# A change to a kernel

A Trainium2 kernel in Tile. Each change is traced through the code before it is run; then its result is given, and at the end why.

## The inputs

From the reference program:

~~~python
D_MODEL = 1024
BATCH = 1
SEQ = 256
DEPTH = 2
N_META = 16
MIX_WIDTH = D_MODEL
HEAD_DIM = 64
SB_WIDTH = MIX_WIDTH // 4
SB_HEADS = SB_WIDTH // HEAD_DIM
SB_BLOCK = 128
DN_WIDTH = MIX_WIDTH // 4
DN_HEADS = DN_WIDTH // HEAD_DIM
DN_CONV = 4
DN_CHUNK = 64
S5_WIDTH = MIX_WIDTH - SB_WIDTH - DN_WIDTH
S5_GROUP = 16
S5_GROUPS = S5_WIDTH // S5_GROUP
S5_STATE = 64
D_FF = ((8 * D_MODEL // 3 + 127) // 128) * 128
IN_SPLITS = (SB_WIDTH, SB_WIDTH, SB_WIDTH, 3 * DN_WIDTH, DN_WIDTH, DN_HEADS, DN_HEADS, S5_WIDTH)
IN_WIDTH = sum(IN_SPLITS)
EPS = 1e-6
kernel_name = 'hymba_sb_deltanet_s5_macaron'
_first_inputs = setup_inputs
_narrow_inputs = setup_inputs
~~~

The reference program's inputs, by name, type and shape:

~~~text
x: float32 [1, 256, 1024]
meta_tokens: float32 [16, 1024]
ffn1_norm: float32 [2, 1024]
ffn1_w_gate: float32 [2, 1024, 2816]
ffn1_w_up: float32 [2, 1024, 2816]
ffn1_w_down: float32 [2, 2816, 1024]
mix_norm: float32 [2, 1024]
w_in: float32 [2, 1024, 2312]
sb_out_norm: float32 [2, 64]
dn_conv_w: float32 [2, 4, 768]
dn_a_log: float32 [2, 4]
dn_dt_bias: float32 [2, 4]
dn_out_norm: float32 [2, 64]
s5_a_re: float32 [2, 32, 64]
s5_a_im: float32 [2, 32, 64]
s5_log_dt: float32 [2, 32]
s5_b_re: float32 [2, 32, 64, 16]
s5_b_im: float32 [2, 32, 64, 16]
s5_c_re: float32 [2, 32, 16, 64]
s5_c_im: float32 [2, 32, 16, 64]
s5_d: float32 [2, 512]
s5_w_glu: float32 [2, 512, 512]
s5_b_glu: float32 [2, 512]
s5_out_norm: float32 [2, 512]
w_out: float32 [2, 1024, 1024]
ffn2_norm: float32 [2, 1024]
ffn2_w_gate: float32 [2, 1024, 2816]
ffn2_w_up: float32 [2, 1024, 2816]
ffn2_w_down: float32 [2, 2816, 1024]
final_norm: float32 [1024]
~~~

## The kernel

This version passes the check below. Parts that the changes do not touch are left out, as marked.

~~~python
import math
from contextlib import ExitStack
import concourse.bass as bass
import concourse.tile as tile
from concourse import mybir
from concourse._compat import with_exitstack
F32 = mybir.dt.float32
F32R = mybir.dt.float32r
BF16 = mybir.dt.bfloat16
I32 = mybir.dt.int32
AF = mybir.ActivationFunctionType
ALU = mybir.AluOpType
AX = mybir.AxisListType
PSUM = bass.MemoryType.PSUM
P = 128
NMETA = 16
SEQ = 256
T = NMETA + SEQ
TP = 288
D = 1024
NB = D // P
F = 2816
NF = F // P
INW = 2312
DEPTH = 2
NQ = 16
NCH = T // 4
EPS = 1e-6
MAGIC = 12582912.0
TWO_PI = 6.283185
NEG = -1e30
TOK = ((0, 128), (128, 128), (256, 16))
SET_SILU = "silu_and_others"
SET_LNEXP = "natural_log_exp_and_others"
SET_GELU = "gelu_apprx_tanh_and_others"
def bc(ap, axis, n):
    return ap.unsqueeze(axis).to_broadcast([*ap.shape[:axis], n, *ap.shape[axis:]])
def f32(ap):
    return ap.bitcast(F32)
class Trunk:
    def __init__(self, ctx, tc, a, out):
        self.ctx, self.tc, self.nc, self.a, self.out = ctx, tc, tc.nc, a, out
        pool = lambda n, b, **k: ctx.enter_context(tc.tile_pool(name=n, bufs=b, **k))
# ... lines 44 to 48 left out
        self.ps = pool("ps", 1, space=PSUM)
# ... lines 50 to 53 left out
        self.blocks = (0, 4)
    def psum(self, tag, nm):
        return self.ps.tile([P, 512], F32, tag=tag, name=nm, bufs={"g": 3, "d": 3, "s": 2}[tag])
    def order(self, after, before):
        self.tc.add_manual_dep(
            after, before.name,
            mybir.DependencyInfo(mybir.DependencyClass.NoSync, mybir.DependencyReason.DATA),
            reason="activation tables",
        )
    def phase(self, name):
        i = self.nc.scalar.preload_act_table_set(name)
        i = getattr(i, "ins", i)
        for p in self.since:
            self.order(i, p)
        if not self.since and self.load_ins is not None:
            self.order(i, self.load_ins)
        self.since = []
        self.load_ins = i
    def act(self, out, in_, func, **k):
        i = self.nc.scalar.activation(out, in_, func, **k)
        i = getattr(i, "ins", i)
        if self.load_ins is not None:
            self.order(i, self.load_ins)
        self.since.append(i)
    def rsqrt(self, R, ms, t):
        V = self.nc.vector
        V.tensor_scalar(R.bitcast(I32), ms.bitcast(I32), 1, None, op0=ALU.logical_shift_right)
        V.tensor_scalar(R.bitcast(I32), R.bitcast(I32), -1, 0x5F3759DF, op0=ALU.mult, op1=ALU.add)
        for _ in range(3):
            V.tensor_tensor(t, R, R, op=ALU.mult)
            V.scalar_tensor_tensor(t, t, -0.5, ms, op0=ALU.mult, op1=ALU.mult)
            V.scalar_tensor_tensor(R, t, 1.5, R, op0=ALU.add, op1=ALU.mult)
    def weights(self, src, kn, cols, lo_engine=None):
        nc = self.nc
        n = kn * cols
        view = lambda t: t[:, :n].rearrange("p (k f) -> p k f", k=kn)
        r = self.raw.tile([P, 1056], F32, tag="raw", name="raw")
        for s, c0, c1 in src if isinstance(src, list) else [(src, 0, cols)]:
            nc.sync.dma_start(view(r)[:, :, c0:c1], s.rearrange("(k p) f -> p k f", p=P))
        h = self.wsp.tile([P, 1056], F32R, tag="wh", name="wh")
        l = self.wsp.tile([P, 1056], F32R, tag="wl", name="wl")
        nc.scalar.activation(h[:, :n], r[:, :n], AF.Copy)
        if lo_engine is None:
            self.nw += 1
            lo_engine = nc.gpsimd if self.lo_pool and self.nw % self.lo_pool == 0 else nc.vector
        lo_engine.tensor_tensor(l[:, :n], r[:, :n], f32(h[:, :n]), op=ALU.subtract)
        return view(h), view(l)
    def mm3(self, p, wh, wl, xh, xl, first, last):
        mm = self.nc.tensor.matmul
        mm(p, wh, xh, start=first, stop=False)
        mm(p, wh, xl, start=False, stop=False)
        mm(p, wl, xh, start=False, stop=last)
    def project_g(self, src, cols, tags, t0=0, blocks=None):
        blocks = blocks or self.blocks
        nb = (cols + P - 1) // P
        ps = [self.psum(tags[i % len(tags)], "proj") for i in range(nb)]
        for k0 in blocks:
            rows = slice(k0 * P, k0 * P + 512)
            s = [(w[rows], c0, c1) for w, c0, c1 in src] if isinstance(src, list) else src[rows]
            h, l = self.weights(s, 4, cols)
            for j in range(nb):
                w = min(P, cols - j * P)
                for k in range(4):
                    self.mm3(ps[j][:w, :T - t0], h[:, k, j * P:j * P + w], l[:, k, j * P:j * P + w],
                             self.xh[:, k0 + k, t0:], self.xl[:, k0 + k, t0:],
                             k0 == blocks[0] and k == 0, k0 == blocks[-1] and k == 3)
            if k0 != blocks[-1]:
                yield
        return ps
    def project(self, *args):
        g = self.project_g(*args)
        while True:
            try:
                next(g)
            except StopIteration as e:
                return e.value
    def masks(self):
        nc, c = self.nc, self.const
        V, G, PE = nc.vector, nc.gpsimd, nc.tensor
        mk = lambda nm, sh=[P, P], d=F32: c.tile(sh, d, name=nm)
        with self.tc.tile_pool(name="mk", bufs=1) as t:
            it = lambda nm: t.tile([P, P], I32, name=nm)
            ft = lambda nm: t.tile([P, P], F32, name=nm)
# ... lines 137 to 151 left out
            EQ = {}
# ... lines 153 to 163 left out
            self.triIc, self.m8c, idc = mk("triIc", [P, 32]), mk("m8c", [P, 32]), t.tile([P, 32], F32, name="idc")
# ... lines 165 to 189 left out
    def load_params(self, t):
        nc, a, c = self.nc, self.a, self.const
        q = nc.scalar
        prm = t.tile([P, P], F32, name="prm0")
# ... lines 194 to 208 left out
        self.prm = c.tile([P, row], F32, name="prm")
# ... lines 210 to 214 left out
        self.s5g = g("s5_out_norm", pat="p (l b) -> p l b", l=DEPTH)
        self.bglu = g("s5_b_glu", pat="p (l b) -> p l b", l=DEPTH)
        self.cw = g("dn_conv_w", pat="p (l k b) -> p l k b", l=DEPTH, k=4)
        self.dng = g("dn_out_norm", pat="p (l b) -> p l b", l=DEPTH)
        self.sbg = g("sb_out_norm", pat="p (l b) -> p l b", l=DEPTH)
    def finish_params(self, t):
        nc, a, c = self.nc, self.a, self.const
        V, PE = nc.vector, nc.tensor
        r = t.tile([1, 2, DEPTH, 4], F32, name="rowp")
        q = t.tile([4, 2, DEPTH], F32, name="colp")
# ... lines 225 to 228 left out
        sel = t.tile([4, P], F32, name="sel32")
# ... lines 230 to 233 left out
        gp = c.tile([P, 2, DEPTH, 9], F32, name="gatep")
        pv = p[:, :16].rearrange("p (i l h) -> p i l h", i=2, l=DEPTH)
# ... lines 236 to 241 left out
        V.tensor_scalar(self.bglu, self.bglu, 0.5, None, op0=ALU.mult)
    def load_x(self):
        nc = self.nc
        self.xT = self.res.tile([P, NB, T], F32, name="xT")
        self.xh = self.res.tile([P, NB, T], F32R, name="xh")
        self.xl = self.res.tile([P, NB, T], F32R, name="xl")
        with self.tc.tile_pool(name="xin", bufs=1) as xp:
            ts = []
            for i, (src, s0, t0, n) in enumerate((("x", 0, 16, 128), ("x", 128, 144, 128), ("meta_tokens", 0, 0, 16))):
                t = xp.tile([P, D], F32, name=f"xin{i}")
# ... lines 252 to 260 left out
    def first_weights(self):
        pass
    def norm_begin(self, gain):
        self.gt = gain
        self.acc = None
    def norm_block(self, b, t0=0):
        nc = self.nc
        x = self.xT[:, b, t0:]
        nc.scalar.activation(self.xh[:, b, t0:], x, AF.Copy, scale=self.gt[:, b:b + 1])
        nc.vector.scalar_tensor_tensor(self.xl[:, b, t0:], x, self.gt[:, b:b + 1], f32(self.xh[:, b, t0:]),
                                       op0=ALU.mult, op1=ALU.subtract)
        sq = self.small.tile([P, T], F32, tag="sq", name="sq", bufs=2)
        nc.scalar.activation(sq[:, t0:], x, AF.Square)
        if self.acc is None:
            self.acc = sq
        else:
            acc = self.small.tile([P, T], F32, tag="acc", name="acc", bufs=2)
            nc.gpsimd.tensor_tensor(acc[:, t0:], self.acc[:, t0:], sq[:, t0:], op=ALU.add)
            self.acc = acc
    def rms(self, acc, n, t0, out):
        nc = self.nc
        V, PE = nc.vector, nc.tensor
        w = (T - t0) // 4
        p = self.psum("s", "pms")
        for c in range(4):
            PE.matmul(p[:w, c:c + 1], acc[:, t0 + c * w:t0 + c * w + w], self.ones[:, 0:1], start=True, stop=True)
        tl = lambda nm: self.small.tile([P, 4], F32, tag=nm, name=nm, bufs=2)[:w]
        ms, R, nw = tl("rms"), tl("rR"), tl("rn")
        V.tensor_scalar(ms, p[:w, :4], 1.0 / n, EPS, op0=ALU.mult, op1=ALU.add)
        self.rsqrt(R, ms, nw)
        p = self.psum("s", "pR")
        for c in range(4):
            PE.matmul(p[:, t0 + c * w:t0 + c * w + w], R[:, c:c + 1].to_broadcast([w, P]), self.ident[:w, :w], start=True, stop=True)
        nc.scalar.activation(out[:, t0:], p[:, t0:T], AF.Copy)
    def norm_end(self, t0=0):
        self.R = self.small.tile([P, T], F32, tag="R", name="R", bufs=1)
        self.rms(self.acc, D, t0, self.R)
    def ffn(self, which, l, nxt):
        nc, a = self.nc, self.a
        V, G, PE = nc.vector, nc.gpsimd, nc.tensor
# ... lines 301 to 303 left out
        N = T - t0
        self.norm_end(t0)
        R = self.R[:, t0:]
        with ExitStack() as es:
            hp = es.enter_context(self.tc.tile_pool(name="ffn", bufs=1))
            hh = hp.tile([P, NF, T], F32R, name="hh")
            hl = hp.tile([P, NF, T], F32R, name="hl")
# ... lines 311 to 315 left out
            for c in range(F // 256):
                cs = slice(c * 256, c * 256 + 256)
                pg = self.project(wg[:, cs], 256, ("g",), t0)
                pu = self.project(wu[:, cs], 256, ("d",), t0)
                for j in range(2):
                    f = c * 2 + j
                    g1 = hp.tile([P, T], F32, tag="g1", name="g1", bufs=2)[:, :N]
                    V.tensor_tensor(g1, pg[j][:, :N], R, op=ALU.mult)
                    self.act(g1, g1, AF.Silu)
                    G.tensor_tensor(g1, g1, R, op=ALU.mult)
                    h = hp.tile([P, T], F32, tag="h", name="h", bufs=2)[:, :N]
                    V.tensor_tensor(h, pu[j][:, :N], g1, op=ALU.mult)
                    nc.scalar.activation(hh[:, f, :N], h, AF.Copy)
                    G.tensor_tensor(hl[:, f, :N], h, f32(hh[:, f, :N]), op=ALU.subtract)
                next(side, None)
            for _ in side:
                pass
            if last:
                self.down_last(wd, hh, hl, hp)
                return
            self.norm_begin(nxt)
            for c in range(4):
# ... lines 338 to 353 left out
    def tokens_out(self, tmp):
        nc = self.nc
        self.gfin = tmp.tile([P, D], F32, name="gfin")
        nc.scalar.dma_start(self.gfin, self.a["final_norm"].unsqueeze(0).to_broadcast([P, D]))
        self.xtok = [tmp.tile([P, D], F32, name=f"xtok{i}") for i in range(2)]
# ... lines 359 to 368 left out
    def down_last(self, wd, hh, hl, tmp):
        nc = self.nc
        V, A, PE = nc.vector, nc.scalar, nc.tensor
# ... lines 372 to 380 left out
        for i in range(2):
            ss = tmp.tile([P, 2], F32, tag="ss", name="ss", bufs=2)
            ms, R, nw = (tmp.tile([P, 1], F32, tag=f"f{n}", name=f"f{n}", bufs=2) for n in ("ms", "R", "nw"))
            x = self.xtok[i]
            for e in range(2):
                es = slice(e * 512, e * 512 + 512)
                V.scalar_tensor_tensor(x[:, es], pd[i][e], 0.5, x[:, es], op0=ALU.mult, op1=ALU.add)
                j = tmp.tile([P, 512], F32, tag="junk", name="junk", bufs=1)
# ... lines 389 to 396 left out
    def exp_acc(self, o, x, shape, nm, pool):
        V = self.nc.vector
        t = lambda n, d=F32: pool.tile(shape, d, tag=f"ea{nm}{n}", name=f"ea{n}", bufs=1)
# ... lines 400 to 402 left out
        V.tensor_scalar(k, k, MAGIC, None, op0=ALU.subtract)
# ... lines 404 to 410 left out
        V.tensor_scalar(k, k, 127.0, 8388608.0, op0=ALU.add, op1=ALU.mult)
        V.tensor_copy(ki, k)
        V.tensor_tensor(o, pl, ki.bitcast(F32), op=ALU.mult)
    def s5_alloc(self):
        c, G = self.const, self.nc.gpsimd
        self.W1 = [c.tile([P, NQ, P], F32, name=f"W1{i}") for i in range(2)]
        self.W2 = [c.tile([P, NQ, 4, 2, 16], F32, name=f"W2{i}") for i in range(2)]
        self.M0 = c.tile([P, NQ, P], F32, name="M0")
        for t in self.W2:
            G.memset(t, 0.0)
        self.cs = c.tile([P, NQ, NCH], F32, name="cs")
        self.sn = c.tile([P, NQ, NCH], F32, name="sn")
        self.dec = c.tile([P, NQ], F32, name="dec")
    def s5_tables(self, l, tmp):
        nc, a = self.nc, self.a
        V, G, PE = nc.vector, nc.gpsimd, nc.tensor
        G.memset(self.M0, 0.0)
        def small(nm):
            return tmp.tile([P, NQ], F32, tag=f"s_{nm}", name=nm, bufs=1)
        def tt(o, x, y, op, e=V):
            e.tensor_tensor(o, x, y, op=op)
            return o
        def frac(o, src, t):
            V.tensor_scalar(t, src, MAGIC, MAGIC, op0=ALU.add, op1=ALU.subtract)
            tt(o, src, t, ALU.subtract)
            V.tensor_scalar(o, o, 0.5, -0.5, op0=ALU.min, op1=ALU.max)
            return o
        pin = tmp.tile([NQ, 3, P], F32, name="pin")
        nc.sync.dma_start(pin[:, 0, :], a["s5_a_re"][l].rearrange("(q g) p -> q (g p)", g=2))
        nc.sync.dma_start(pin[:, 1, :], a["s5_a_im"][l].rearrange("(q g) p -> q (g p)", g=2))
        ld = tmp.tile([NQ, 2], F32, name="ld")
# ... lines 442 to 447 left out
        prm = tmp.tile([P, 3, NQ], F32, name="prm")
# ... lines 449 to 456 left out
        V.tensor_scalar(q4, r, 0.25, None, op0=ALU.add)
        frac(rc, q4, t)
        sth, cth, sh = small("sth"), small("cth"), small("sh")
        self.act(sth, r, AF.Sin, scale=TWO_PI)
        self.act(cth, rc, AF.Sin, scale=TWO_PI)
        self.act(sh, r, AF.Sin, scale=TWO_PI / 2)
        ex = small("ex")
        self.exp_acc(ex, x, [P, NQ], "x", tmp)
        V.tensor_scalar(ex, ex, 1.0, None, op0=ALU.subtract)
        xc, po = small("xc"), small("po")
# ... lines 467 to 473 left out
        mk = tmp.tile([P, NQ], I32, name="mk")
# ... lines 475 to 477 left out
        V.tensor_scalar(e1, em, 1.0, None, op0=ALU.add)
# ... lines 479 to 481 left out
        pw = tmp.tile([P, 2, 5, NQ], F32, name="pw")
# ... lines 483 to 511 left out
        V.tensor_scalar(q4, r, 4.0, None, op0=ALU.mult)
        frac(r4, q4, t)
        V.tensor_scalar(r4h, r4, 6144.0, 6144.0, op0=ALU.add, op1=ALU.subtract)
        tt(r4l, r4, r4h, ALU.subtract)
        for q0 in range(0, NQ, 4):
            qs = slice(q0, q0 + 4)
            ph = tmp.tile([P, 4, NCH], F32, tag="ph", name="ph", bufs=2)
            p2 = tmp.tile([P, 4, NCH], F32, tag="ph2", name="ph2", bufs=2)
            G.tensor_tensor(ph, bc(r4h[:, qs], 2, NCH), bc(self.io, 1, 4), op=ALU.mult)
            frac(ph, ph, p2)
            G.tensor_tensor(p2, bc(r4l[:, qs], 2, NCH), bc(self.io, 1, 4), op=ALU.mult)
            G.tensor_tensor(ph, ph, p2, op=ALU.add)
            frac(ph, ph, p2)
            self.act(self.sn[:, qs], ph, AF.Sin, scale=TWO_PI)
            V.tensor_scalar(ph, ph, 0.25, None, op0=ALU.add)
            frac(ph, ph, p2)
            self.act(self.cs[:, qs], ph, AF.Sin, scale=TWO_PI)
            if q0 in (4, 12):
                yield
        Bb = tmp.tile([P, 2, NQ, 16], F32, name="Bb")
        br = tmp.tile([P, NQ, 16], F32, name="br")
        bi = tmp.tile([P, NQ, 16], F32, name="bi")
        nc.sync.dma_start(br, a["s5_b_re"][l].rearrange("(q g) p c -> (g p) q c", g=2))
        nc.sync.dma_start(bi, a["s5_b_im"][l].rearrange("(q g) p c -> (g p) q c", g=2))
        t3 = tmp.tile([P, NQ, 16], F32, name="t3")
        t4 = tmp.tile([P, NQ, 16], F32, name="t4")
        crb, cib = bc(cr, 2, 16), bc(ci, 2, 16)
        tt(t3, br, crb, ALU.mult, G)
        tt(t4, bi, cib, ALU.mult, G)
        tt(Bb[:, 0], t3, t4, ALU.subtract, G)
        tt(t3, bi, crb, ALU.mult, G)
        tt(t4, br, cib, ALU.mult, G)
        tt(Bb[:, 1], t3, t4, ALU.add, G)
        CT = tmp.tile([P, 2, NQ, 16], F32, name="CT")
        for o, src in enumerate((a["s5_c_re"][l], a["s5_c_im"][l])):
            cin = tmp.tile([P, 4, 2, 64], F32, tag="cin", name="cin", bufs=1)
# ... lines 548 to 550 left out
            for i in range(4):
                PE.transpose(p[:, i * P:(i + 1) * P], cin[:, i].rearrange("p g k -> p (g k)"), self.ident)
            pv = p.rearrange("p (q g c) -> p q g c", g=2, c=16)
            for g in range(2):
                V.tensor_copy(CT[64 * g:64 * g + 64, o], pv[64 * g:64 * g + 64, :, g, :])
        yield
        for k in range(1, 5):
# ... lines 558 to 560 left out
            for g in range(2):
                s = slice(64 * g, 64 * g + 64)
                tt(self.W2[0][s, :, k - 1, g, :], t3[s], t4[s], ALU.subtract, G)
            tt(t3, CT[:, 0], ai, ALU.mult, G)
            tt(t4, CT[:, 1], ar, ALU.mult, G)
# ... lines 566 to 569 left out
            if k in (2, 4):
                yield
        dd = tmp.tile([32, NQ], F32, name="dd")
        with nc.allow_non_contiguous_dma(reason="small parameters"):
            nc.sync.dma_start(dd, a["s5_d"][l].rearrange("(q r) -> r q", r=32))
        Dd = tmp.tile([32, NQ, 32], F32, name="Dd")
        G.tensor_tensor(Dd, bc(self.ident[:32, :32], 1, NQ), bc(dd, 2, 32), op=ALU.mult)
        VB = [tmp.tile([P, 4, 4, 2, 16], F32, name=f"VB{o}") for o in range(2)]
        C0 = [tmp.tile([P, 4, 2, 16], F32, name=f"C0{o}") for o in range(2)]
# ... lines 579 to 581 left out
        for b in range(4):
# ... lines 583 to 587 left out
            for j in range(4):
                k = 3 - j
                ar, ai = bc(pw[:, 0, k, qs], 2, 16), bc(pw[:, 1, k, qs], 2, 16)
                for o in range(2):
# ... lines 592 to 599 left out
                    for g in range(2):
                        s = slice(64 * g, 64 * g + 64)
                        tt(VB[o][s, :, j, g, :], u[s], v[s], ALU.add if o else ALU.subtract, G)
            for o in range(2):
                p = self.psum("s", "pw1")
                for i in range(4):
                    PE.transpose(p[:, i * P:(i + 1) * P], VB[o][:, i].rearrange("p j g c -> p (j g c)"), self.ident)
                nc.scalar.activation(self.W1[o][:, qs, :].rearrange("p q m -> p (q m)"), p, AF.Copy)
            p = self.psum("s", "pm0")
            for i in range(4):
# ... lines 610 to 616 left out
            R0 = tmp.tile([32, 4, P], F32, tag="R0", name="R0", bufs=1)
# ... lines 618 to 627 left out
    def s5(self, u):
        nc, tmp = self.nc, self.tmp
        V, G, A, PE = nc.vector, nc.gpsimd, nc.scalar, nc.tensor
        tl = lambda nm, n: tmp.tile([P, 4, NCH], F32, tag="s5" + nm, name=nm, bufs=n)
        U = tmp.tile([P, 4, 4, NCH], F32, name="s5U")
# ... lines 633 to 639 left out
        def increments(r):
            pp = []
            for o in range(2):
                p = self.psum("s", "pinc")
                for b in range(4):
                    PE.matmul(p[:, b * NCH:(b + 1) * NCH], self.W1[o][:, 4 * b + r, :], U[:, r, b, :], start=True, stop=True)
                pp.append(p[:, :T].rearrange("p (b c) -> p b c", b=4))
            cs, sn = self.cs[:, r::4], self.sn[:, r::4]
            w = [tl("w", 4) for _ in range(4)]
            z = [tl("z", 4) for _ in range(2)]
            V.tensor_tensor(w[0], pp[0], cs, op=ALU.mult)
            V.tensor_tensor(w[3], pp[0], sn, op=ALU.mult)
            V.tensor_tensor(w[1], pp[1], sn, op=ALU.mult)
            V.tensor_tensor(w[2], pp[1], cs, op=ALU.mult)
            G.tensor_tensor(z[0], w[0], w[1], op=ALU.add)
            G.tensor_tensor(z[1], w[2], w[3], op=ALU.subtract)
            return z
        def states(r, z):
            cs, sn = self.cs[:, r::4], self.sn[:, r::4]
            for b in range(4):
                d = self.dec[:, 4 * b + r:4 * b + r + 1].to_broadcast([P, NCH])
                for o in range(2):
                    V.tensor_tensor_scan(z[o][:, b, :], d, z[o][:, b, :], 0.0, op0=ALU.mult, op1=ALU.add)
            w = [tl("w", 4) for _ in range(4)]
            S = [tl("S", 4) for _ in range(2)]
            G.tensor_tensor(w[0], z[0], cs, op=ALU.mult)
            V.tensor_tensor(w[1], z[1], sn, op=ALU.mult)
            G.tensor_tensor(w[2], z[1], cs, op=ALU.mult)
            V.tensor_tensor(w[3], z[0], sn, op=ALU.mult)
            for k in range(2):
                G.memset(S[k][:, :, 0:1], 0.0)
            G.tensor_tensor(S[0][:, :, 1:], w[0][:, :, :-1], w[1][:, :, :-1], op=ALU.subtract)
            V.tensor_tensor(S[1][:, :, 1:], w[2][:, :, :-1], w[3][:, :, :-1], op=ALU.add)
            return S
        def outputs(r, S):
            p = self.psum("s", "pY")
            for b in range(4):
                q = 4 * b + r
                po = p[:, b * NCH:(b + 1) * NCH]
                PE.matmul(po, self.M0[:, q, :], U[:, r, b, :], start=True, stop=False)
                for k in range(2):
                    PE.matmul(po, self.W2[k][:, q].rearrange("p k g c -> p (k g c)"), S[k][:, b, :], start=False, stop=k == 1)
            for t in range(4):
                o = u[32 * r:32 * r + 32].rearrange("p b (c t) -> p b c t", t=4)[:, :, :, t]
                self.act(o, p[32 * t:32 * t + 32, :T].rearrange("p (b c) -> p b c", b=4), AF.Gelu_apprx_tanh)
        z = increments(0)
        yield
        for r in range(4):
            S = states(r, z)
            yield
            if r < 3:
                z = increments(r + 1)
                yield
            if r == 0:
                self.phase(SET_GELU)
            outputs(r, S)
            yield
    def dn_tile(self, sh, nm, b=1):
        return self.tmp.tile(sh, F32, tag="d_" + nm, name=nm, bufs=b)
    def c288(self, nm):
        return self.tmp.tile([P, TP], F32, tag="c", name=nm, bufs=6)
    def m576(self, nm):
        return self.tmp.tile([P, 576], F32, tag="m", name=nm, bufs=4)
    def dn_gates(self, l, qkv, ba):
        nc, tmp = self.nc, self.tmp
        V, G, A, PE = nc.vector, nc.gpsimd, nc.scalar, nc.tensor
        psum = lambda nm: self.psum("d", nm)
        tl, c288 = self.dn_tile, self.c288
# ... lines 708 to 723 left out
        self.act(bet, bet, AF.Tanh, scale=0.5)
        V.tensor_scalar(bet, bet, 0.5, 0.5, op0=ALU.mult, op1=ALU.add)
# ... lines 726 to 729 left out
        V.scalar_tensor_tensor(g, x, 0.0, g, op0=ALU.max, op1=ALU.add)
        V.tensor_tensor(g, g, nea, op=ALU.mult)
# ... lines 732 to 767 left out
        EI = []
        for c in range(2):
# ... lines 770 to 776 left out
            E = self.m576("E")[:, :512].rearrange("p (h i) -> p h i", h=4)
# ... lines 778 to 785 left out
        V.tensor_tensor(Et, Et, self.triIc, op=ALU.mult)
# ... lines 787 to 810 left out
        hsl = lambda h: slice(64 * (h % 2), 64 * (h % 2) + 64)
# ... lines 812 to 818 left out
    def dn_values(self, qkv):
        V, PE = self.nc.vector, self.nc.tensor
        tl, bet, qk = self.dn_tile, self.bet, self.qk
        hsl = lambda h: slice(64 * (h % 2), 64 * (h % 2) + 64)
        self.vb, self.kg = [], []
        for c in range(2):
            pv = self.psum("d", "pv")
            for b in range(2):
                PE.transpose(pv[:, b * P:b * P + P], qkv[:, 4 + b, c * P:c * P + P], self.ident)
                PE.transpose(pv[:, 256 + b * P:256 + b * P + P], qk[:, 2 + b, c * P:c * P + P], self.ident)
            v, k = tl([P, 4, 64], "vb", 2), tl([P, 4, 64], "kg", 2)
            pvv = pv.rearrange("p (h d) -> p h d", d=64)
            V.tensor_tensor(v, pvv[:, 0:4], bc(bet[:, 4 * c:4 * c + 4], 2, 64), op=ALU.mult)
            V.tensor_tensor(k, pvv[:, 4:8], bc(self.egl[:, 4 * c:4 * c + 4], 2, 64), op=ALU.mult)
            self.vb.append(v)
            self.kg.append(k)
        pv = self.psum("d", "pvt")
        for h in range(4):
            PE.matmul(pv[32 * h:32 * h + 32, 0:64], qkv[hsl(h), 4 + h // 2, 256:288], self.ident[hsl(h), hsl(h)], start=True, stop=True)
        self.vbt = tl([P, 64], "vbt")
        V.tensor_scalar(self.vbt, pv[:, 0:64], bet[:, 8:9], None, op0=ALU.mult)
    def dn(self, qkv):
        nc, tmp = self.nc, self.tmp
        V, G, A, PE = nc.vector, nc.gpsimd, nc.scalar, nc.tensor
        psum = lambda nm: self.psum("d", nm)
        tl, c288, m576 = self.dn_tile, self.c288, self.m576
        hsl = lambda h: slice(64 * (h % 2), 64 * (h % 2) + 64)
# ... lines 846 to 849 left out
        HH = (0, 2, 1, 3)
# ... lines 851 to 861 left out
        V.tensor_tensor(L8, L32, bc(self.m8c, 1, 9), op=ALU.mult)
# ... lines 863 to 893 left out
        for k in range(2):
# ... lines 895 to 898 left out
            X = t9("X32")
# ... lines 900 to 920 left out
        X = qf[:, 1024:1280].rearrange("p (u i) -> p u i", i=32)
# ... lines 922 to 924 left out
        py = psum("py2")
# ... lines 926 to 942 left out
        X = m576("X128")[:, :512].rearrange("p (u i) -> p u i", i=64)
        A.copy(X[hi].rearrange("p u i -> p (u i)"), px[hi, :])
        yield
        py = psum("py3")
# ... lines 947 to 953 left out
        S = None
        for c in range(2):
# ... lines 956 to 991 left out
            S = Sn
# ... lines 993 to 1002 left out
        pv = psum("pvt2")
# ... lines 1004 to 1010 left out
        sq = m576("osq").rearrange("p (u d) -> p u d", d=64)
        A.activation(sq, o, AF.Square)
        ms, R = tl([P, 9], "oms"), tl([P, 9], "oR")
        V.tensor_reduce(ms, sq, axis=AX.X, op=ALU.add)
        V.tensor_scalar(ms, ms, 1.0 / 64, EPS, op0=ALU.mult, op1=ALU.add)
        self.rsqrt(R, ms, tl([P, 9], "onw"))
        V.tensor_tensor(o, o, bc(R, 2, 64), op=ALU.mult)
        self.o = o
    def dn_out(self, zg, slot):
        nc = self.nc
        V, G, A, PE = nc.vector, nc.gpsimd, nc.scalar, nc.tensor
        o = self.o
        hsl = lambda h: slice(64 * (h % 2), 64 * (h % 2) + 64)
        od = self.dn_tile([P, 2, 64], "od")
        G.tensor_copy(od, bc(o[:, 8], 1, 2))
        for b in range(2):
            po = self.psum("d", "po")
            for c in range(2):
                PE.transpose(po[:, c * P:c * P + P], o[:, 4 * c + 2 * b:4 * c + 2 * b + 2].rearrange("p h d -> p (h d)"), self.ident)
            PE.transpose(po[:, 256:256 + P], od.rearrange("p x d -> p (x d)"), self.ident)
            y = self.c288("dy")[:, :T]
            V.tensor_tensor(y[:, :256], po[:, :256], zg[:, b, :256], op=ALU.mult)
            for h in (2 * b, 2 * b + 1):
                V.tensor_tensor(y[hsl(h), 256:T], po[hsl(h), 256 + 32 * h:256 + 32 * h + 16], zg[hsl(h), b, 256:T], op=ALU.mult)
            A.activation(self.xh[:, slot + b, :], y, AF.Copy)
            G.tensor_tensor(self.xl[:, slot + b, :], y, f32(self.xh[:, slot + b, :]), op=ALU.subtract)
    def sb(self, l, q, k, v, slot):
        nc, tmp = self.nc, self.tmp
        V, G, A, PE = nc.vector, nc.gpsimd, nc.scalar, nc.tensor
        psum = lambda nm: self.psum("s", nm)
        flat = lambda t: t.rearrange("p q m -> p (q m)")
        wf, ef, mf = flat(self.W1[0]), flat(self.W1[1]), flat(self.M0)
        v64 = lambda t: t.rearrange("p (c h d) -> p c h d", h=4, d=64)
        vt, o = v64(mf[:, 0:768]), v64(mf[:, 768:1536])
        G.memset(o[:, 2], 0.0)
        for i in range(2):
            G.memset(ef[:, 864 * i + 416:864 * i + 432], NEG)
        for c, (t0, n) in enumerate(TOK):
            pv = psum("pvs")
            for b in range(2):
                PE.transpose(pv[:n, b * P:b * P + P], v[:, b, t0:t0 + n], self.ident)
            A.copy(vt[:n, c].rearrange("p h d -> p (h d)"), pv[:n, :256])
        yield
        W = [wf[:, h * 432:h * 432 + 432] for h in range(4)]
        Z = {}
# ... lines 1056 to 1069 left out
        def weights(h):
            z, e = Z[h]
            pS = psum("pSb")
            PE.matmul(pS[:, 0:272], self.sufI, e[:, 0:272], start=True, stop=False)
            PE.matmul(pS[:, 128:272], self.ones, e[:, 272:416], start=False, stop=False)
            PE.matmul(pS[:, 256:272], self.ones, e[:, 416:432], start=False, stop=True)
            PE.matmul(pS[:, 272:416], self.sufI, e[:, 272:416], start=True, stop=False)
            PE.matmul(pS[:, 400:416], self.ones, e[:, 416:432], start=False, stop=True)
            PE.matmul(pS[:, 416:432], self.sufI, e[:, 416:432], start=True, stop=True)
            V.tensor_tensor(W[h], z, pS[:, :432], op=ALU.subtract)
            self.act(W[h], W[h], AF.Exp)
# ... lines 1081 to 1088 left out
        KT = (((0, 0),), ((0, 128), (1, 272)), ((0, 256), (1, 400), (2, 416)))
        for c, (t0, n) in enumerate(TOK):
            po = psum("pob")
            for h in range(4):
                for i, (kt, c0) in enumerate(KT[c]):
                    kn = TOK[kt][1]
                    PE.matmul(po[:n, h * 64:h * 64 + 64], W[h][:kn, c0:c0 + n], vt[:kn, kt, h, :],
                              start=i == 0, stop=i == len(KT[c]) - 1)
            A.copy(o[:n, c].rearrange("p h d -> p (h d)"), po[:n, :256])
        yield
        tl = lambda nm: tmp.tile([P, 12], F32, name=nm)
        ms, R = tl("bms"), tl("bR")
        of = o.rearrange("p c h d -> p (c h) d")
        sq = ef[:, :768].rearrange("p (u d) -> p u d", d=64)
        A.activation(sq, of, AF.Square)
        V.tensor_reduce(ms, sq, axis=AX.X, op=ALU.add)
        V.tensor_scalar(ms, ms, 1.0 / 64, EPS, op0=ALU.mult, op1=ALU.add)
        self.rsqrt(R, ms, tl("bnw"))
        V.tensor_tensor(of, of, bc(R, 2, 64), op=ALU.mult)
        yield
        for b in range(2):
            po = psum("pots")
            for c, (t0, n) in enumerate(TOK):
                PE.transpose(po[:, t0:t0 + n], o[:n, c, 2 * b:2 * b + 2].rearrange("p h d -> p (h d)"), self.ident[:n, :n])
# ... lines 1113 to 1115 left out
    def weave(self, a, b, na=1, nb=1):
        live = [[a, na], [b, nb]]
        while live:
            for x in list(live):
                for _ in range(x[1]):
                    try:
                        next(x[0])
                    except StopIteration:
                        live.remove(x)
                        break
            yield
    def go(self, g):
        for _ in g:
            pass
    def glu(self, l, gy):
        nc = self.nc
        V, G, A = nc.vector, nc.gpsimd, nc.scalar
        gh, gl = self.xh[:, 4:8], self.xl[:, 4:8]
        for b in range(4):
            A.activation(gh[:, b, :], gy[:, b, :], AF.Copy)
            G.tensor_tensor(gl[:, b, :], gy[:, b, :], f32(gh[:, b, :]), op=ALU.subtract)
        yield
        acc = None
        gate = []
        for c in range(2):
            ps = [self.psum("g", "pglu") for _ in range(2)]
            h, lo = self.weights(self.a["s5_w_glu"][l][:, c * 256:c * 256 + 256], 4, 256)
            for j in range(2):
                for kk in range(4):
                    self.mm3(ps[j][:, :T], h[:, kk, j * P:j * P + P], lo[:, kk, j * P:j * P + P],
                             gh[:, kk, :], gl[:, kk, :], kk == 0, kk == 3)
            for j in range(2):
                b = 2 * c + j
                t = self.c288("th")[:, :T]
                self.act(t, ps[j][:, :T], AF.Tanh, scale=0.5, bias=self.bglu[:, l, b:b + 1])
                V.tensor_scalar(t, t, 0.5, 0.5, op0=ALU.mult, op1=ALU.add)
                G.tensor_tensor(gy[:, b, :], gy[:, b, :], t, op=ALU.mult)
            yield
        for b in range(4):
            s = self.c288("gsq")[:, :T]
            A.activation(s, gy[:, b, :], AF.Square)
            A.activation(gh[:, b, :], gy[:, b, :], AF.Copy, scale=self.s5g[:, l, b:b + 1])
            V.scalar_tensor_tensor(gl[:, b, :], gy[:, b, :], self.s5g[:, l, b:b + 1], f32(gh[:, b, :]),
                                   op0=ALU.mult, op1=ALU.subtract)
            if acc is None:
                acc = s
            else:
                n = self.c288("gacc")[:, :T]
                G.tensor_tensor(n, acc, s, op=ALU.add)
                acc = n
        yield
        self.R5 = self.tmp.tile([P, T], F32, name="R5")
        self.rms(acc, 512, 0, self.R5)
    def w_out_s5(self, l):
        nc = self.nc
        for c in range(4):
            ps = yield from self.project_g(self.a["w_out"][l][:, c * 256:c * 256 + 256], 256, ("g",), 0, (4,))
            for j in range(2):
                t = self.c288("wo")[:, :T]
                d = 2 * c + j
                nc.vector.tensor_tensor(t, ps[j][:, :T], self.R5, op=ALU.mult)
                nc.gpsimd.tensor_tensor(self.xT[:, d, :], self.xT[:, d, :], t, op=ALU.add)
    def mixer(self, l, nxt):
        nc, a = self.nc, self.a
        V, G, A, PE = nc.vector, nc.gpsimd, nc.scalar, nc.tensor
        w_in, w_out = a["w_in"][l], a["w_out"][l]
        self.norm_end()
        R = self.R
        self.lo_pool = 3
        with ExitStack() as es:
            self.tmp = tmp = es.enter_context(self.tc.tile_pool(name="mix", bufs=1))
            c288 = self.c288
            qkv = tmp.tile([P, 6, TP], F32, name="qkv")
            G.memset(qkv[:, :, T:], 0.0)
            ba = tmp.tile([8, TP], F32, name="ba")
# ... lines 1191 to 1206 left out
            for c in (1, 0, 2):
                self.go(conv(c))
            u = tmp.tile([P, 4, T], F32, name="s5u")
            def project_s5():
                for c in range(2):
                    ps = yield from self.project_g(w_in[:, 1800 + c * 256:2056 + c * 256], 256, ("g",))
                    for j in range(2):
                        V.tensor_tensor(u[:, 2 * c + j, :], ps[j][:, :T], R, op=ALU.mult)
            q, k, v, zr = (tmp.tile([P, 2, T], F32, name=f"p{n}") for n in "qkvz")
            def project_sb():
                for c0, dst in ((0, q), (256, k), (512, v), (1536, zr)):
                    ps = yield from self.project_g(w_in[:, c0:c0 + 256], 256, ("g",))
                    for j in range(2):
                        V.scalar_tensor_tensor(dst[:, j, :], ps[j][:, :T], 0.125 if c0 == 0 else 1.0, R, op0=ALU.mult, op1=ALU.mult)
            def chain():
                yield from self.weave(self.s5(u), project_sb())
                yield from self.glu(l, u)
                self.phase(SET_LNEXP)
                yield from self.weave(self.sb(l, q, k, v, 0), self.w_out_s5(l))
            def deltanet():
                self.dn_values(qkv)
                yield from self.dn(qkv)
            self.go(self.weave(self.dn_gates(l, qkv, ba), project_s5()))
            self.go(self.weave(deltanet(), chain()))
            self.phase(SET_SILU)
            for b in range(2):
                self.act(zr[:, b, :], zr[:, b, :], AF.Silu)
                V.tensor_scalar(zr[:, b, :], zr[:, b, :], self.dng[:, l], None, op0=ALU.mult)
            self.dn_out(zr, 2)
            self.norm_begin(nxt)
            for d0 in (4, 6, 0, 2):
                ps = self.project(w_out[:, d0 * P:d0 * P + 256], 256, ("g",), 0, (0,))
                for j in range(2):
                    V.tensor_tensor(self.xT[:, d0 + j, :], ps[j][:, :T], self.xT[:, d0 + j, :], op=ALU.add)
                for d in {4: (4, 5), 6: (6, 7), 0: (), 2: (0, 1, 2, 3)}[d0]:
                    self.norm_block(d)
            self.blocks = (4, 0)
        self.lo_pool = 0
    def run(self):
        self.phase(SET_SILU)
        self.masks()
        self.s5_alloc()
        self.norm_begin(self.gain["ffn1_norm"][:, 0])
        for b in range(NB):
            self.norm_block(b)
        for l in range(DEPTH):
            last = l == DEPTH - 1
            self.ffn("ffn1", l, self.gain["mix_norm"][:, l])
            self.mixer(l, self.gain["ffn2_norm"][:, l])
            self.ffn("ffn2", l, None if last else self.gain["ffn1_norm"][:, l + 1])
_INS = ['x', 'meta_tokens', 'ffn1_norm', 'ffn1_w_gate', 'ffn1_w_up', 'ffn1_w_down', 'mix_norm', 'w_in',
# ... lines 1258 to 1260 left out
_OUTS = [((1, SEQ, D), 'float32')]
@with_exitstack
def trunk_kernel(ctx: ExitStack, tc: tile.TileContext, args, out):
    Trunk(ctx, tc, args, out).run()
def kernel(**inputs):
# ... lines 1266 to 1272 left out
    for name in _INS:
        a = _np.ascontiguousarray(inputs[name])
        arrays[f"in_{name}_dram"] = a
        args[name] = nc.dram_tensor(f"in_{name}_dram", a.shape, _mybir.dt.from_np(a.dtype), kind="ExternalInput").ap()
    shape, dtype = _OUTS[0]
    out = nc.dram_tensor("out_0_dram", shape, _mybir.dt.from_np(_np.dtype(dtype)), kind="ExternalOutput").ap()
# ... lines 1279 to 1283 left out
~~~

## The check

Each version is built for the chip and then run in the instruction-level simulator with its race detector on. The run must end, and the outputs must be finite and agree with the reference within bounds. A version can fail by a data race, a semaphore race, a deadlock, NaN or inf, wrong values, a read of memory that it has not written, or a refusal by the build. The simulator fills memory that was never written with NaN and refuses most reads of bytes that still belong to an earlier tile. Tile gives a tile its slot at its first write; tiles of one tag take their slots in the order in which the code first writes them, while other ready work may be reordered; a deadlock over slots is found when the kernel is built. The race detector takes semaphore waits and drains, with what follows from them, as order. Queue order serves between TensorE's matmuls and transposes, except in the row-tile case below; on another engine it does not order a compute instruction's write after an earlier compute instruction's read, whatever the distance. It also counts as data races, when nothing orders them, two engines on one PSUM bank and 32-partition quadrant, reads included; two matmuls from different row tiles of one tiling mode into one bank and quadrant; and two Pool instructions in which different Q7 cores both read or both write the same 16 partitions, the cores being counted from each operand's start partition. A wait on an engine's compute instruction covers its earlier compute instructions. Most reads of SBUF or PSUM bytes last written under another tensor's name are refused, padding included.

## Change 1, to the kernel above

~~~diff
--- before.py
+++ after.py
@@ -322,12 +322,12 @@
                     g1 = hp.tile([P, T], F32, tag="g1", name="g1", bufs=2)[:, :N]
                     V.tensor_tensor(g1, pg[j][:, :N], R, op=ALU.mult)
                     self.act(g1, g1, AF.Silu)
-                    G.tensor_tensor(g1, g1, R, op=ALU.mult)
+                    V.tensor_tensor(g1, g1, R, op=ALU.mult)
                     h = hp.tile([P, T], F32, tag="h", name="h", bufs=2)[:, :N]
                     V.tensor_tensor(h, pu[j][:, :N], g1, op=ALU.mult)
                     nc.scalar.activation(hh[:, f, :N], h, AF.Copy)
                     G.tensor_tensor(hl[:, f, :N], h, f32(hh[:, f, :N]), op=ALU.subtract)
-                next(side, None)
+                    next(side, None)
             for _ in side:
                 pass
             if last:
@@ -526,8 +526,7 @@
             V.tensor_scalar(ph, ph, 0.25, None, op0=ALU.add)
             frac(ph, ph, p2)
             self.act(self.cs[:, qs], ph, AF.Sin, scale=TWO_PI)
-            if q0 in (4, 12):
-                yield
+            yield
         Bb = tmp.tile([P, 2, NQ, 16], F32, name="Bb")
         br = tmp.tile([P, NQ, 16], F32, name="br")
         bi = tmp.tile([P, NQ, 16], F32, name="bi")
@@ -542,6 +541,7 @@
         tt(t3, bi, crb, ALU.mult, G)
         tt(t4, br, cib, ALU.mult, G)
         tt(Bb[:, 1], t3, t4, ALU.add, G)
+        yield
         CT = tmp.tile([P, 2, NQ, 16], F32, name="CT")
         for o, src in enumerate((a["s5_c_re"][l], a["s5_c_im"][l])):
             cin = tmp.tile([P, 4, 2, 64], F32, tag="cin", name="cin", bufs=1)
@@ -553,7 +553,7 @@
             pv = p.rearrange("p (q g c) -> p q g c", g=2, c=16)
             for g in range(2):
                 V.tensor_copy(CT[64 * g:64 * g + 64, o], pv[64 * g:64 * g + 64, :, g, :])
-        yield
+            yield
         for k in range(1, 5):
             ar, ai = bc(pw[:, 0, k, :], 2, 16), bc(pw[:, 1, k, :], 2, 16)
             tt(t3, CT[:, 0], ar, ALU.mult, G)
@@ -567,8 +567,7 @@
             for g in range(2):
                 s = slice(64 * g, 64 * g + 64)
                 V.tensor_scalar(self.W2[1][s, :, k - 1, g, :], t3[s], -1.0, None, op0=ALU.mult)
-            if k in (2, 4):
-                yield
+            yield
         dd = tmp.tile([32, NQ], F32, name="dd")
         with nc.allow_non_contiguous_dma(reason="small parameters"):
             nc.sync.dma_start(dd, a["s5_d"][l].rearrange("(q r) -> r q", r=32))
@@ -600,6 +599,7 @@
                     for g in range(2):
                         s = slice(64 * g, 64 * g + 64)
                         tt(VB[o][s, :, j, g, :], u[s], v[s], ALU.add if o else ALU.subtract, G)
+            yield
             for o in range(2):
                 p = self.psum("s", "pw1")
                 for i in range(4):
@@ -646,7 +646,7 @@
                 pp.append(p[:, :T].rearrange("p (b c) -> p b c", b=4))
             cs, sn = self.cs[:, r::4], self.sn[:, r::4]
             w = [tl("w", 4) for _ in range(4)]
-            z = [tl("z", 4) for _ in range(2)]
+            z = [tl("z", 8) for _ in range(2)]
             V.tensor_tensor(w[0], pp[0], cs, op=ALU.mult)
             V.tensor_tensor(w[3], pp[0], sn, op=ALU.mult)
             V.tensor_tensor(w[1], pp[1], sn, op=ALU.mult)
@@ -661,7 +661,7 @@
                 for o in range(2):
                     V.tensor_tensor_scan(z[o][:, b, :], d, z[o][:, b, :], 0.0, op0=ALU.mult, op1=ALU.add)
             w = [tl("w", 4) for _ in range(4)]
-            S = [tl("S", 4) for _ in range(2)]
+            S = z
             G.tensor_tensor(w[0], z[0], cs, op=ALU.mult)
             V.tensor_tensor(w[1], z[1], sn, op=ALU.mult)
             G.tensor_tensor(w[2], z[1], cs, op=ALU.mult)
@@ -682,18 +682,16 @@
             for t in range(4):
                 o = u[32 * r:32 * r + 32].rearrange("p b (c t) -> p b c t", t=4)[:, :, :, t]
                 self.act(o, p[32 * t:32 * t + 32, :T].rearrange("p (b c) -> p b c", b=4), AF.Gelu_apprx_tanh)
-        z = increments(0)
+        Z = [None] * 4
+        Z[0] = increments(0)
         yield
         for r in range(4):
-            S = states(r, z)
-            yield
             if r < 3:
-                z = increments(r + 1)
+                Z[r + 1] = increments(r + 1)
                 yield
-            if r == 0:
-                self.phase(SET_GELU)
-            outputs(r, S)
-            yield
+            states(r, Z[r])
+            yield
+        self.s5_outputs = [lambda r=r: outputs(r, Z[r]) for r in range(4)]
     def dn_tile(self, sh, nm, b=1):
         return self.tmp.tile(sh, F32, tag="d_" + nm, name=nm, bufs=b)
     def c288(self, nm):
@@ -1029,9 +1027,9 @@
                 PE.transpose(po[:, c * P:c * P + P], o[:, 4 * c + 2 * b:4 * c + 2 * b + 2].rearrange("p h d -> p (h d)"), self.ident)
             PE.transpose(po[:, 256:256 + P], od.rearrange("p x d -> p (x d)"), self.ident)
             y = self.c288("dy")[:, :T]
-            V.tensor_tensor(y[:, :256], po[:, :256], zg[:, b, :256], op=ALU.mult)
+            V.tensor_tensor(y[:, :256], po[:, :256], zg[b][:, :256], op=ALU.mult)
             for h in (2 * b, 2 * b + 1):
-                V.tensor_tensor(y[hsl(h), 256:T], po[hsl(h), 256 + 32 * h:256 + 32 * h + 16], zg[hsl(h), b, 256:T], op=ALU.mult)
+                V.tensor_tensor(y[hsl(h), 256:T], po[hsl(h), 256 + 32 * h:256 + 32 * h + 16], zg[b][hsl(h), 256:T], op=ALU.mult)
             A.activation(self.xh[:, slot + b, :], y, AF.Copy)
             G.tensor_tensor(self.xl[:, slot + b, :], y, f32(self.xh[:, slot + b, :]), op=ALU.subtract)
     def sb(self, l, q, k, v, slot):
@@ -1039,10 +1037,9 @@
         V, G, A, PE = nc.vector, nc.gpsimd, nc.scalar, nc.tensor
         psum = lambda nm: self.psum("s", nm)
         flat = lambda t: t.rearrange("p q m -> p (q m)")
-        wf, ef, mf = flat(self.W1[0]), flat(self.W1[1]), flat(self.M0)
+        wf, ef = flat(self.W1[0]), flat(self.W1[1])
         v64 = lambda t: t.rearrange("p (c h d) -> p c h d", h=4, d=64)
-        vt, o = v64(mf[:, 0:768]), v64(mf[:, 768:1536])
-        G.memset(o[:, 2], 0.0)
+        vt, o = tmp.tile([P, 3, 4, 64], F32, name="vt"), v64(ef[:, 0:768])
         for i in range(2):
             G.memset(ef[:, 864 * i + 416:864 * i + 432], NEG)
         for c, (t0, n) in enumerate(TOK):
@@ -1086,6 +1083,7 @@
                 yield
             weights(h)
             yield
+        G.memset(o[:, 2], 0.0)
         KT = (((0, 0),), ((0, 128), (1, 272)), ((0, 256), (1, 400), (2, 416)))
         for c, (t0, n) in enumerate(TOK):
             po = psum("pob")
@@ -1099,7 +1097,7 @@
         tl = lambda nm: tmp.tile([P, 12], F32, name=nm)
         ms, R = tl("bms"), tl("bR")
         of = o.rearrange("p c h d -> p (c h) d")
-        sq = ef[:, :768].rearrange("p (u d) -> p u d", d=64)
+        sq = ef[:, 768:1536].rearrange("p (u d) -> p u d", d=64)
         A.activation(sq, of, AF.Square)
         V.tensor_reduce(ms, sq, axis=AX.X, op=ALU.add)
         V.tensor_scalar(ms, ms, 1.0 / 64, EPS, op0=ALU.mult, op1=ALU.add)
@@ -1154,27 +1152,19 @@
         for b in range(4):
             s = self.c288("gsq")[:, :T]
             A.activation(s, gy[:, b, :], AF.Square)
-            A.activation(gh[:, b, :], gy[:, b, :], AF.Copy, scale=self.s5g[:, l, b:b + 1])
-            V.scalar_tensor_tensor(gl[:, b, :], gy[:, b, :], self.s5g[:, l, b:b + 1], f32(gh[:, b, :]),
-                                   op0=ALU.mult, op1=ALU.subtract)
             if acc is None:
                 acc = s
             else:
                 n = self.c288("gacc")[:, :T]
-                G.tensor_tensor(n, acc, s, op=ALU.add)
+                V.tensor_tensor(n, acc, s, op=ALU.add)
                 acc = n
-        yield
-        self.R5 = self.tmp.tile([P, T], F32, name="R5")
-        self.rms(acc, 512, 0, self.R5)
-    def w_out_s5(self, l):
-        nc = self.nc
-        for c in range(4):
-            ps = yield from self.project_g(self.a["w_out"][l][:, c * 256:c * 256 + 256], 256, ("g",), 0, (4,))
-            for j in range(2):
-                t = self.c288("wo")[:, :T]
-                d = 2 * c + j
-                nc.vector.tensor_tensor(t, ps[j][:, :T], self.R5, op=ALU.mult)
-                nc.gpsimd.tensor_tensor(self.xT[:, d, :], self.xT[:, d, :], t, op=ALU.add)
+        R5 = self.c288("R5")[:, :T]
+        self.rms(acc, 512, 0, R5)
+        yield
+        for b in range(4):
+            V.scalar_tensor_tensor(gy[:, b, :], gy[:, b, :], self.s5g[:, l, b:b + 1], R5, op0=ALU.mult, op1=ALU.mult)
+            A.activation(gh[:, b, :], gy[:, b, :], AF.Copy)
+            G.tensor_tensor(gl[:, b, :], gy[:, b, :], f32(gh[:, b, :]), op=ALU.subtract)
     def mixer(self, l, nxt):
         nc, a = self.nc, self.a
         V, G, A, PE = nc.vector, nc.gpsimd, nc.scalar, nc.tensor
@@ -1212,35 +1202,46 @@
                     ps = yield from self.project_g(w_in[:, 1800 + c * 256:2056 + c * 256], 256, ("g",))
                     for j in range(2):
                         V.tensor_tensor(u[:, 2 * c + j, :], ps[j][:, :T], R, op=ALU.mult)
-            q, k, v, zr = (tmp.tile([P, 2, T], F32, name=f"p{n}") for n in "qkvz")
+            q, k, v = (tmp.tile([P, 2, T], F32, name=f"p{n}") for n in "qkv")
             def project_sb():
-                for c0, dst in ((0, q), (256, k), (512, v), (1536, zr)):
+                for c0, dst in ((0, q), (256, k), (512, v)):
                     ps = yield from self.project_g(w_in[:, c0:c0 + 256], 256, ("g",))
                     for j in range(2):
                         V.scalar_tensor_tensor(dst[:, j, :], ps[j][:, :T], 0.125 if c0 == 0 else 1.0, R, op0=ALU.mult, op1=ALU.mult)
-            def chain():
-                yield from self.weave(self.s5(u), project_sb())
-                yield from self.glu(l, u)
-                self.phase(SET_LNEXP)
-                yield from self.weave(self.sb(l, q, k, v, 0), self.w_out_s5(l))
             def deltanet():
                 self.dn_values(qkv)
                 yield from self.dn(qkv)
+            def attention():
+                yield from project_sb()
+                yield from self.sb(l, q, k, v, 0)
             self.go(self.weave(self.dn_gates(l, qkv, ba), project_s5()))
-            self.go(self.weave(deltanet(), chain()))
+            self.go(self.weave(deltanet(), self.weave(self.s5(u), attention())))
+            self.phase(SET_GELU)
+            for f in self.s5_outputs:
+                f()
             self.phase(SET_SILU)
-            for b in range(2):
-                self.act(zr[:, b, :], zr[:, b, :], AF.Silu)
-                V.tensor_scalar(zr[:, b, :], zr[:, b, :], self.dng[:, l], None, op0=ALU.mult)
+            ps = self.project(w_in[:, 1536:1792], 256, ("g",))
+            zr = [c288("zr")[:, :T] for _ in range(2)]
+            for z, p in zip(zr, ps):
+                V.tensor_tensor(z, p[:, :T], R, op=ALU.mult)
+                self.act(z, z, AF.Silu)
+                V.tensor_scalar(z, z, self.dng[:, l], None, op0=ALU.mult)
             self.dn_out(zr, 2)
+            def w_out_half():
+                for d0 in (4, 6, 0, 2):
+                    ps = self.project(w_out[:, d0 * P:d0 * P + 256], 256, ("g",), 0, (0,))
+                    for j in range(2):
+                        V.tensor_tensor(self.xT[:, d0 + j, :], ps[j][:, :T], self.xT[:, d0 + j, :], op=ALU.add)
+                    yield
+            self.go(self.weave(self.glu(l, u), w_out_half()))
             self.norm_begin(nxt)
-            for d0 in (4, 6, 0, 2):
-                ps = self.project(w_out[:, d0 * P:d0 * P + 256], 256, ("g",), 0, (0,))
+            for d0 in (0, 2, 4, 6):
+                ps = self.project(w_out[:, d0 * P:d0 * P + 256], 256, ("g",), 0, (4,))
                 for j in range(2):
                     V.tensor_tensor(self.xT[:, d0 + j, :], ps[j][:, :T], self.xT[:, d0 + j, :], op=ALU.add)
-                for d in {4: (4, 5), 6: (6, 7), 0: (), 2: (0, 1, 2, 3)}[d0]:
+                for d in {0: (0, 1), 2: (2, 3), 4: (), 6: (4, 5, 6, 7)}[d0]:
                     self.norm_block(d)
-            self.blocks = (4, 0)
+            self.blocks = (0, 4)
         self.lo_pool = 0
     def run(self):
         self.phase(SET_SILU)
~~~

### Trace

1. The hunks in order.
- ffn: the second `g1` multiply moves from Pool to Vector, and `next(side, None)` runs once per `j`.
- s5_tables: more `yield` points between table stages; no buffers change.
- s5 increments/states: tag `s5z` goes from 4 to 8 slots, tag `s5S` goes away, and `S = z`.
- s5 loop: `Z[0..3]` are kept, and `outputs` is deferred to `self.s5_outputs`.
- dn_out: `zg` becomes a list of two tiles.
- sb: `vt` becomes its own tile, `o` moves to `ef[:, 0:768]`, `sq` to `ef[:, 768:1536]`, and `M0` is no longer scratch.
- glu: `R5` comes from tag `c` and is applied before the hi/lo split; `w_out_s5` is removed.
- mixer: `sb` is now woven with `s5`; `zr` is projected late in tag `c`; `w_out` is run in two halves; `blocks` stays (0, 4).

2. ffn. `V.tensor_tensor(g1, g1, R, op=ALU.mult)` has all operands in SBUF, legal on Vector. `side` may be stepped up to 22 times, and `for _ in side: pass` drains what remains. The step closes there. Part of `ffn` is left out, including where `side` is made.

3. s5_tables. Do the added yields split a producer from a consumer? `cin` has `bufs=1`, and its transposes precede the yield inside the `o` loop. The `p` from tag "s" is copied to `CT` before that yield. `VB` is written before its new yield and read after it, and the generator resumes in order. Closed by the `V.tensor_copy(CT[...])` line for the PSUM tile.

4. z slots. Calls are increments(0), (1), (2), (3), two z tiles each: 8 tiles in 8 slots, none recycled before the deferred outputs. Does `S = z` destroy data still wanted? Four `w` products read `z[0]`, `z[1]` first; then `G.memset(S[k][:, :, 0:1], 0.0)` and the subtract/add overwrite them from `w` only. Tile tracks these accesses and places the waits. Tag `w` has 4 slots, and each group of four is consumed inside its call. Closed.

5. Space. Bytes per partition: z + S held 4 + 4 slots of 1088 and z now holds 8, net 0; `vt` adds 3072; `zr` (2176) and `R5` (1088) leave. The net is below zero, so no sum is needed.

6. sb against s5. Previously `sb` ran only after `s5` and `glu` had finished, so `wf, ef` could alias `W1[0]` and `W1[1]` freely. The line is now `self.weave(self.s5(u), attention())`, and `increments(r)` still reads `self.W1[o][:, 4 * b + r, :]`. Question: does `sb` begin to write `ef` before increments(3) is issued?

7. Steps of `s5`, by its yields: #1 and #2 the copies into `U`; #3 increments(0); #4 increments(1); #5 states(0); #6 increments(2); #7 states(1); #8 increments(3); #9 states(2); #10 states(3).

8. Steps of `attention`: `project_g` with blocks (0, 4) yields once per call, and `project_sb` now makes three calls. #1 q block 0; #2 q block 4, then k block 0; #3 k block 4, then v block 0; #4 v block 4, evacuation of v, then straight into `sb` up to its first `yield`. The part of `sb` inside #4 includes `G.memset(ef[:, 864 * i + 416:864 * i + 432], NEG)` for i = 0, 1.

9. The inner weave takes one step from each per round, `s5` first. Rounds 1 to 4 thus issue attention #4 after increments(1) but two rounds before increments(2) at round 6 and four before increments(3) at round 8. The outer weave with `deltanet` only paces whole inner rounds and cannot change this order.

10. Which elements? `ef` is W1[1] flattened with 128 columns per q. Columns 416:432 lie in q = 3 (384:512), m = 32:48. Columns 1280:1296 lie in q = 10, m = 0:16. q = 10 means r = 2, b = 2, issued in round 6. q = 3 means r = 3, b = 0, issued in round 8. So increments(3) loads `self.W1[1][:, 3, :]` with -1e30 in 16 columns, unless later writes change them. Tile keeps program order between memset and matmul, so this is an ordered read of wrong data under the same tensor name: no race, no unwritten read.

11. Round 5 also runs attention #5, which reaches the score code. Those lines are left out. NEG is set once for two buffers while four heads use them, which suggests the pad stays NEG through the heads; this is an inference. In either case W1 no longer holds table data for r = 3, so the S5 result is corrupted.

12. Size of the damage with NEG in place. `pp[1]` on partitions 32:48, b = 0, is about -1e30 times a sum over `U`: about 1e30 to 1e31, finite. The `cs`/`sn` products and the scan with `dec` keep it finite. `outputs(3)` sends it through W2 into `u[96:128]` and `AF.Gelu_apprx_tanh`; positive values stay near 1e30. In `glu`, `A.activation(s, gy[:, b, :], AF.Square)` gives about 1e60, above the fp32 maximum near 3.4e38: inf. `rms` passes inf into `rsqrt`, where `V.scalar_tensor_tensor(t, t, -0.5, ms, ...)` gives -inf, and the following trips give inf and NaN that reach `xT`.

13. Remaining places. `M0` and `W2`, read by the deferred outputs, are no longer overwritten by `sb`. `self.s5_outputs` is set when the generator ends, and the weave runs it to its end. `glu` writes `xh[:, 4:8]` while `w_out_half` with blocks (0,) reads slots 0 to 3: disjoint. `R5` and `zr` in tag `c` are consumed before six newer tiles need their slots. In `dn_out`, `zg[b]` starts at partition 0 and the `hsl(h)` slices keep their quadrants. `phase(SET_LNEXP)` before `sb` is gone; the phase in force comes from left-out lines, so it is not judged.

14. Weighing. The overwrite of W1[1], q = 3, before increments(3) is fixed by program order on every schedule. Finite wrong values are possible only if the unseen score lines replace every NEG with moderate numbers. The likelier course is 1e30 squared into inf in `glu`. The forecast is that inf or NaN is met first, with wrong values as the second possibility.

Verdict before the run: it produces NaN or inf (chance of passing: 4 in 100).

### Result

The version produced NaN or inf.

~~~text
NonfiniteError: dt.float32@s5u_3534_set:[[1088, 128], [1, 272]]_acted has 3384 nonfinite elements, 9.71966911764706%
~~~

## Trying a fix

Steps 6 to 12 found it: `Square` on one `s5u` block, 3384 of 128 × 272 elements. `increments(3)` must precede `sb`. Same slip: `zr` is projected after `sb` must have filled `xh` slots 0 and 1 for `w_out_half`; it must precede that, and finished `q` can hold it.

~~~diff
--- before.py
+++ after.py
@@ -1105,4 +1105,7 @@
         V.tensor_tensor(of, of, bc(R, 2, 64), op=ALU.mult)
         yield
+        ps = self.project(self.a["w_in"][l][:, 1536:1792], 256, ("g",))
+        for b in range(2):
+            V.tensor_tensor(q[:, b, :], ps[b][:, :T], self.R, op=ALU.mult)
         for b in range(2):
             po = psum("pots")
@@ -1216,13 +1219,11 @@
                 yield from self.sb(l, q, k, v, 0)
             self.go(self.weave(self.dn_gates(l, qkv, ba), project_s5()))
-            self.go(self.weave(deltanet(), self.weave(self.s5(u), attention())))
+            self.go(self.weave(deltanet(), self.weave(self.s5(u), attention(), 2)))
             self.phase(SET_GELU)
             for f in self.s5_outputs:
                 f()
             self.phase(SET_SILU)
-            ps = self.project(w_in[:, 1536:1792], 256, ("g",))
-            zr = [c288("zr")[:, :T] for _ in range(2)]
-            for z, p in zip(zr, ps):
-                V.tensor_tensor(z, p[:, :T], R, op=ALU.mult)
+            zr = [q[:, b, :] for b in range(2)]
+            for z in zr:
                 self.act(z, z, AF.Silu)
                 V.tensor_scalar(z, z, self.dng[:, l], None, op0=ALU.mult)
~~~

Two `s5` steps per round issue `increments(3)` in round 4, `s5` first, before attention step 4 enters `sb`; both `W1` tables are then free. The gate projection reads intact `xh` and stores into `q`, whose scores are finished, adding no tile. It takes two of three `g` banks and evacuates them in the same step. Left-out lines could read `q` later, write `xh` earlier or leave another activation table in force; each looks unlikely. A pass is expected. Chance of passing: 85 in 100.

The patched version passed the check.

The patched version passes; it was not run on a chip. The patch cures both overwrites by order: `increments(3)` comes before the scratch writes, and the gate projection before the `xh` writes. No run tested either hunk alone. That `Square` was the instruction is likely, not named. That `q` was finished rested on left-out lines. It gives up one-to-one pacing and `zr` in tag `c`. A separate `zr` tile filled in `project_sb` would keep the same order, at 2176 bytes more; whether they fit was not tried.

## Why change 1 failed

The rule comes from the code: scratch may overwrite a part of `W1` only after the last reader of that part's table values is issued, because a dependency tracker keeps program order and does not judge which value was wanted. In the passing kernel `chain` started `sb` after `s5` and `glu` had ended.

The same holds for the second fault, which the failing run did not show: a `w_in` projection, which reads all eight slots of `xh`, must be issued before any slot takes a mixer output. `project_sb`, which then included `zr`, also ended before `sb`.

A chip would be harmed too (not run): program order makes the wrong operand, not the checker.

The trace in hindsight. Steps 6 to 10 decided it: four steps of `attention`, ten of `s5`, and columns 416:432 in q = 3; these recount correctly.

Step 12 has two false details. "through W2 into `u[96:128]`": state partitions 32:48 are g = 0, and `W2` is zero off its own g, so their huge values reach u[96:112]. "the following trips give inf and NaN": after -inf the next trips give +inf, then -inf; NaN could first arise in the matmul with `self.ident`.

Steps 11 and 12 rested on left-out score lines and a guessed magnitude. The first result settles the doubt between overflow and finite wrong values. The patched version's pass shows that the check accepts the activation phases left in doubt by step 13.

Step 13 missed the second fault, and "Finite wrong values are possible only if" in step 14 is false: `zr` would hold finite wrong values whatever became of `NEG`. The write of slots 0 and 1 inside `sb` is inferred: its lines are left out, but `w_out_half` reads slots 0 to 3 and `dn_out(zr, 2)` fills only 2 and 3. No run isolated this fault. Step 13's "no longer overwritten by `sb`" is also wrong for `W2`, which no printed line of `sb` ever wrote.

To carry over. When a change interleaves generators that used to run in sequence, or moves a read past one of them, and one overwrites what another still reads, count the yields of each and find whether the first overwrite is issued before the last read.
